# A change to a kernel

A Trainium2 kernel in raw Bass. Each change is traced through the code before it is run; then its result is given, and at the end why.

## The inputs

From the reference program:

~~~python
D_MODEL = 2048
BATCH = 1
SEQ = 256
DEPTH = 1
BRANCH_W = D_MODEL // 2
N_BRANCHES = 3
CONV_A_WIDTH = 31
ATT_PATTERNS = ((128, 1), (512, 4), (2048, 16))
ATT_GROUPS = len(ATT_PATTERNS)
ATT_HEADS = 8
ATT_HEAD_DIM = BRANCH_W // ATT_HEADS
ATT_W = ATT_GROUPS * ATT_HEADS * ATT_HEAD_DIM
ATT_BLOCK = 128
CONV_C_WIDTH = 3
OFF_Q = 2 * BRANCH_W
OFF_K = OFF_Q + ATT_W
OFF_V = OFF_K + ATT_W
OFF_C = OFF_V + ATT_W
OFF_G = OFF_C + 3 * BRANCH_W
N_IN = OFF_G + N_BRANCHES * D_MODEL
MOE_EXPERTS = 64
MOE_TOPK = 8
MOE_GROUPS = 8
MOE_TOPK_GROUPS = 4
MOE_FFN = D_MODEL // 8
MOE_SHARED_FFN = MOE_FFN
MOE_ROUTED_SCALE = 2.5
MOE_BLOCK = 128
LN_EPS = 1e-5
NEG_INF = -1e30
kernel_name = "hybrid_gated_conformer_dilated_shortconv_moe"
_drawn_inputs = setup_inputs
def setup_inputs(seed: int = 0) -> dict:
    key = jax.random.key(seed)
    ks = jax.random.split(key, 21)
    L, D, F = DEPTH, D_MODEL, MOE_FFN
    beta = (8.0 * DEPTH) ** -0.25
    def nrm(k, shape, scale):
        return jax.random.normal(k, shape, jnp.float32) * scale
    return {
        "x": nrm(ks[0], (BATCH, SEQ, D), 1.0),
        "w_in": nrm(ks[1], (L, D, N_IN), D ** -0.5),
        "conv_a_w": nrm(ks[2], (L, CONV_A_WIDTH, BRANCH_W), CONV_A_WIDTH ** -0.5),
        "conv_a_b": nrm(ks[3], (L, BRANCH_W), 0.01),
        "ln_a_g": 1.0 + nrm(ks[4], (L, BRANCH_W), 0.01),
        "ln_a_b": nrm(ks[5], (L, BRANCH_W), 0.01),
        "conv_c_w": nrm(ks[6], (L, CONV_C_WIDTH, BRANCH_W), CONV_C_WIDTH ** -0.5),
        "w_branch": nrm(ks[7], (L, N_BRANCHES, BRANCH_W, D), BRANCH_W ** -0.5),
        "w_out": nrm(ks[8], (L, D, D), D ** -0.5 * beta),
        "ln1_g": 1.0 + nrm(ks[9], (L, D), 0.01),
        "ln1_b": nrm(ks[10], (L, D), 0.01),
        "router_w": nrm(ks[11], (L, D, MOE_EXPERTS), D ** -0.5),
        "router_bias": nrm(ks[12], (L, MOE_EXPERTS), 0.01),
        "w_gate": nrm(ks[13], (L, MOE_EXPERTS, D, F), D ** -0.5),
        "w_up": nrm(ks[14], (L, MOE_EXPERTS, D, F), D ** -0.5),
        "w_down": nrm(ks[15], (L, MOE_EXPERTS, F, D), F ** -0.5 * beta),
        "ws_gate": nrm(ks[16], (L, D, MOE_SHARED_FFN), D ** -0.5),
        "ws_up": nrm(ks[17], (L, D, MOE_SHARED_FFN), D ** -0.5),
        "ws_down": nrm(ks[18], (L, MOE_SHARED_FFN, D), MOE_SHARED_FFN ** -0.5 * beta),
        "ln2_g": 1.0 + nrm(ks[19], (L, D), 0.01),
        "ln2_b": nrm(ks[20], (L, D), 0.01),
    }
def setup_inputs(seed=0):
    import zlib
    import numpy as np
    out = dict(_drawn_inputs(seed))
    spreads = {}
    factors = {'conv_a_b': 3.419, 'ln_a_g': 4.488, 'ln_a_b': 10.77, 'ln2_g': 33.893, 'ln2_b': 33.377}
    for name, (base, spread) in spreads.items():
        noise = np.random.default_rng([zlib.crc32(name.encode()), seed]).standard_normal(out[name].shape)
        drawn = base * np.exp(spread * noise) if base else spread * noise
        out[name] = __import__('jax').numpy.asarray(drawn.astype(out[name].dtype))
    for name, factor in factors.items():
        out[name] = (out[name] * factor).astype(out[name].dtype)
    return out
~~~

## The kernel

This version passes the check below. Parts that the changes do not touch are left out, as marked.

~~~python
from contextlib import ExitStack
import concourse.bass as bass
from concourse import mybir
P = 128
F32 = mybir.dt.float32
F32R = mybir.dt.float32r
I32 = mybir.dt.int32
U32 = mybir.dt.uint32
ACT = mybir.ActivationFunctionType
ALU = mybir.AluOpType
AX_X = mybir.AxisListType.X
KB = 1024
# ... lines 13 to 25 left out
RING = 6
class Unit:
    def __init__(self, base, length, i, j):
        self.n = base + length * i + j
        self.ring = j % 4
# ... lines 31 to 35 left out
        self.first = isinstance(i, int) and base + length * i + j < 4
        self.first_bank = isinstance(i, int) and base + length * i + j < 2
def build(nc, x, w_in, conv_a_w, conv_a_b, ln_a_g, ln_a_b, conv_c_w, w_branch, w_out, ln1_g, ln1_b,
# ... lines 39 to 53 left out
    E = w_gate.shape[1]
# ... lines 55 to 66 left out
    with ctx:
        base0 = -(-nc.sbuf_base // 32) * 32
        def at(name, shape, dt, kb):
            return nc.alloc_sbuf_tensor_at(name, shape, dt, offset=base0 + int(kb * KB))
        def sem(name):
            return ctx.enter_context(nc.semaphore(name))
# ... lines 73 to 112 left out
        rstd = tiny[:, 16:18]
        w_sum = tiny[:, 18:20]
        w_rcp = tiny[:, 20:22]
        tok_no = tiny[:, 22:24]
        chunk_sum = tiny[:, 24:32].rearrange("p (a c) -> p a c", a=2)
        squares = tiny[:, 32:34]
        minus_mean = tiny[:, 34:36]
        row_total = tiny[:, 36:38]
        eps = tiny[:, 38:39]
        w_last = at("w_last", [P, 2, 2, 2048], F32R, 160)
        merged_hi = at("merged_hi", [P, KT, TOK], F32R, 96)
        merged_lo = at("merged_lo", [P, KT, TOK], F32R, 112)
        acc = at("acc", [P, TT, D], F32, 144)
        ln_g = at("ln_g", [P, D], F32, 128)
        ln_b = at("ln_b", [P, D], F32, 136)
        ring = [at(f"ring{r}", [P, 2, 2048], F32, 16 * r) for r in range(RING)]
        h_hi = at("h_hi", [P, TT, D], F32R, 96)
        h_lo = at("h_lo", [P, TT, D], F32R, 112)
        h_turn = at("h_turn", [P, TT, D], F32, 176)
        y_hi = [at(f"y_hi{r}", [P, D], F32R, 128 + 8 * r) for r in range(2)]
# ... lines 133 to 139 stand in the diff
        ln2_gt = at("ln2_gt", [P, D], F32, 136)
        ln2_bt = at("ln2_bt", [P, D], F32, 184)
        centred = at("centred", [P, TT, D], F32, 160)
        square = at("square", [P, D], F32, 112)
        choice = at("choice", [P, TT, E], F32, 192)
        scores = at("scores", [P, TT, E], F32, 192.5)
        chosen = at("chosen", [P, TT, E], F32, 193)
        slot_of = at("slot_of", [P, TT, E], F32, 193.5)
        weight = at("weight", [P, TT, E], F32, 194)
        iota_slot = at("iota_slot", [P, TOK + SLOTS], F32, 194.5)
        bias_b = at("bias_b", [P, E], F32, 195.75)
        extra = at("extra", [P, E], F32, 195.75)
        job_ends = at("job_ends", [P, E], F32, 196)
        over_row = at("over_row", [P, E], F32, 196.25)
        count_of = at("count_of", [P, E], F32, 196.5)
        job_n = at("job_n", [P, 2, MAX_JOBS], F32, 196.75)
        job_expert = at("job_expert", [P, MAX_JOBS], I32, 197)
        job_first = at("job_first", [P, MAX_JOBS], I32, 197.125)
        quad_w = at("quad_w", [P, TT, 2, 4], F32R, 197.25)
        slot_w = at("slot_w", [P, 2], F32, 197.3125)
# ... lines 160 to 174 left out
        before = at("before", [P, P], F32, 205.75)
# ... lines 176 to 203 left out
        s_x = [sem(f"s_x{tt}") for tt in range(TT)]
        s_par, s_const, s_residue, s_turned, s_xhi, s_xlo = map(sem, (
            "s_par", "s_const", "s_residue", "s_turned", "s_xhi", "s_xlo"))
        s_raw = [sem(f"s_raw{r}") for r in range(2)]
        s_raw_first, s_hi_first, s_lo_first = map(sem, ("s_raw_first", "s_hi_first", "s_lo_first"))
        s_hi, s_lo, s_mm = map(sem, ("s_hi", "s_lo", "s_mm"))
        s_ev = [sem(f"s_ev{r}") for r in range(2)]
        s_scored, s_masked, s_exp, s_norm, s_pturn, s_pt, s_av, s_att = map(sem, (
            "s_scored", "s_masked", "s_exp", "s_norm", "s_pturn", "s_pt", "s_av", "s_att"))
        s_asig, s_glu, s_conv, s_asum, s_acent, s_asq, s_avar, s_astd, s_anorm, s_aout, s_apart = map(sem, (
            "s_asig", "s_glu", "s_conv", "s_asum", "s_acent", "s_asq", "s_avar", "s_astd", "s_anorm", "s_aout", "s_apart"))
        s_main, s_wmain, s_summed, s_gsig, s_chsum, s_cbsum, s_wsum, s_osum = map(sem, (
            "s_main", "s_wmain", "s_summed", "s_gsig", "s_chsum", "s_cbsum", "s_wsum", "s_osum"))
        s_ctap, s_gated, s_added, s_brhi, s_brlo, s_mhi, s_mlo = map(sem, (
            "s_ctap", "s_gated", "s_added", "s_brhi", "s_brlo", "s_mhi", "s_mlo"))
        s_xr, s_lnp, s_var, s_std, s_scaled = map(sem, (
            "s_xr", "s_lnp", "s_var", "s_std", "s_scaled"))
        s_hturn, s_tokact, s_tokdve, s_hhi, s_hlo, s_rw, s_logit, s_score, s_chosen, s_count, s_counted, s_tab, s_bias = map(
            sem, ("s_hturn", "s_tokact", "s_tokdve", "s_hhi", "s_hlo", "s_rw", "s_logit", "s_score", "s_chosen", "s_count",
                  "s_counted", "s_tab", "s_bias"))
        s_tokturn, s_shgu, s_shsig, s_shhid, s_shturn, s_shht, s_shd, s_shacc = map(sem, (
# ... lines 225 to 231 stand in the diff
            "s_spread", "s_spreadt", "s_yhi", "s_ylo", "s_comb", "s_acc"))
        s_ln2p, s_done, s_turned_par, s_par_t, s_jobs, s_jobsel = map(sem, (
            "s_ln2p", "s_done", "s_turned_par", "s_par_t", "s_jobs", "s_jobsel"))
        s_stats, s_eps, s_rowchunk, s_yhic, s_yloc, s_mean, s_square, s_root, s_again, s_jobdone = map(sem, (
            "s_stats", "s_eps", "s_rowchunk", "s_yhic", "s_yloc", "s_mean", "s_square", "s_root", "s_again", "s_jobdone"))
        s_out = [sem(f"s_out{tt}") for tt in range(TT)]
        s_shifted = [sem(f"s_shifted{tt}") for tt in range(TT)]
        s_pool, s_dve = map(sem, ("s_pool", "s_dve"))
        def seg(name, n, length, base):
            return {"name": name, "n": n, "len": length, "base": base, "unroll": name in ("aval", "cc")}
        segs, units = [], 0
        for name, n, length in (("qk0", 6, 4), ("v0", 3, 4), ("aval", CT // 4, 4), ("agate", CT // 4, 4),
                                ("qk1", 6, 4), ("v1", 3, 4), ("cc", CT // 4, 4), ("ch", CT // 4, 4),
                                ("cb", CT // 4, 4), ("gb", 6, 12), ("out", KT // 4, 4)):
            segs.append(seg(name, n, length, units))
            units += n * length
        at_seg = {s["name"]: s for s in segs}
        BASE_OUT = at_seg["out"]["base"]
        def chunk(name, i, c):
            if name in ("qk0", "v0", "qk1", "v1"):
                first = {"qk": 0, "v0": 6, "v1": 6}[name if name in ("v0", "v1") else "qk"]
                col = OFF_Q + first * C + i * C + int(name[-1]) * (C // 2) + c * 256
            elif name == "aval":
                col = i * 512 + c * 256
            elif name == "agate":
                col = C + i * 512 + c * 256
            elif name in ("cb", "cc", "ch"):
                col = OFF_C + ("cb", "cc", "ch").index(name) * C + i * 512 + c * 256
            elif name == "gb" and c < 4:
                col = OFF_G + i * (D // 2) + c * 256
            elif name == "gb":
                return w_branch_v[:, bass.ds((i // 2) * CT, CT), bass.ds((i % 2) * (D // 2) + (c - 4) * 512, 512)]
            else:
                return w_out_v[:, :, bass.ds(i * 512 + c * 256, 256)]
            return w_in_v[:, :, bass.ds(col, 256)]
# ... lines 267 to 272 left out
        def tiles(ring, u, w):
            return ring[:, u.ring, :].rearrange("p (t c) -> p t c", t=CT if w else KT)
        def is_first_unit(u):
            return isinstance(u.n, int) and u.n == 0
        def in_first_pair(u):
            return isinstance(u.n, int) and u.n < 2
        def in_last_pair(u):
            return isinstance(u.n, int) and u.n >= units - 2
# ... lines 281 to 304 left out
        def stream(eng, per_unit, evacuate, after, evicts_first=()):
            prev = None
            for s in segs:
                def body(i, s=s, prev=prev):
                    for j in range(s["len"]):
                        u = Unit(s["base"], s["len"], i, j)
                        late = isinstance(i, int) and i == 0 and (s["name"], j) in evicts_first
                        if not late:
                            per_unit(s["name"], i, j, u)
                        if j >= 3:
                            if s["name"] == "out" and isinstance(i, int) and i == LAST_OUT:
# ... lines 316 to 318 left out
                        elif s["name"] == "out" and isinstance(i, int) and i == LAST_OUT and j >= 1:
                            pass
                        elif not (isinstance(i, int) and i == 0):
                            jj = s["len"] + j - 3
                            evacuate(s["name"], i - 1, jj, Unit(s["base"], s["len"], i - 1, jj))
                        elif prev is not None:
# ... lines 325 to 328 left out
                        after(s["name"], i, j)
                body(0)
                if s["unroll"]:
                    for i in range(1, s["n"]):
                        body(i)
                elif s["name"] == "out":
                    with eng.Fori(1, s["n"] - 1) as i:
                        body(i)
                    body(s["n"] - 1)
                else:
                    with eng.Fori(1, s["n"]) as i:
                        body(i)
                prev = s
        LAST_OUT = KT // 4 - 1
        last_order = (0, 2, 1, 3)
        PAIRS = E // 2
        QUAD_SHARED = 5
        def unit_number(p, j, extra):
            return 6 * p + j + extra
        def unit_slot(j, extra):
# ... lines 349 to 356 stand in the diff
                body(q, 0)
            shared_down()
            with eng.Fori(QUAD_SHARED, QUADS - 1) as q:
                body(q, 1)
            body(QUADS - 1, 1)
        def is_first(q):
            return isinstance(q, int) and q == 0
        def is_last(q):
            return isinstance(q, int) and q == QUADS - 1
        def job_count(eng):
            eng.wait_ge(s_jobs, 1)
            return eng.value_load(jobs[0:1, 0:1], min_val=0, max_val=MAX_JOBS)
        def evacuated(eng, name):
            for r in range(2):
                eng.wait_ge(s_ev[r], at_seg[name]["base"] // 2)
        def for_more_jobs(eng, n_jobs, job, then=None):
            with eng.If(n_jobs > 2):
                with eng.Fori(1, MAX_JOBS // 2) as i:
                    with eng.If(n_jobs > 2 * i):
                        job(i)
# ... lines 377 to 389 left out
        def _(sp):
            for tt in range(TT):
                sp.dma_start(x_rows[:, tt, :], x2[tt * P:(tt + 1) * P, :]).then_inc(s_x[tt], 16)
            def load_parameters():
                row = 0
                for v, k in ((conv_a_w[0, 0:16], 16), (conv_a_w[0, 16:TAPS_A], TAPS_A - 16), (conv_a_b, 1), (ln_a_g, 1),
                             (ln_a_b, 1), (conv_c_w[0], TAPS_C)):
                    sp.dma_start(par_rows[row:row + k, :], v).then_inc(s_par, 16)
                    row += k
            for s in segs:
                def body(i, s=s):
                    for c in range(s["len"] // 2):
                        u = Unit(s["base"], s["len"], i, 2 * c)
                        if is_first_unit(u):
                            whole = raw[u.raw][:, :].rearrange("p (t c) -> p t c", t=KT)
                            for h, landed in enumerate((s_raw_first, s_raw[u.raw])):
                                part = slice(h * (KT // 2), (h + 1) * (KT // 2))
                                sp.dma_start(whole[:, part, :], chunk(s["name"], i, c)[:, part, :]).then_inc(landed, 16)
                            continue
                        if not u.first:
                            sp.wait_ge(s_lo, u.n - 2)
                        if s["name"] == "gb" and c >= 4:
                            dst = raw[u.raw][:, :].rearrange("p (t c) -> p t c", t=CT)
                        else:
                            dst = raw[u.raw][:, :].rearrange("p (t c) -> p t c", t=KT)
                        sp.dma_start(dst, chunk(s["name"], i, c)).then_inc(s_raw[u.raw], 16)
                body(0)
                if s["name"] == "qk0":
                    load_parameters()
                with sp.Fori(1, s["n"]) as i:
                    body(i)
            for n, v in enumerate((sh_gate_v, sh_up_v)):
                sp.wait_ge(s_lo, units - 2 + 2 * n)
                sp.dma_start(ring[n][:, :, :].rearrange("p a m -> p (a m)"),
                             v[0:1, :, :].rearrange("e p m -> (e p) m")).then_inc(s_w[n], 16)
            sp.wait_ge(s_mm, units)
            def pair_source(j, e):
                if j < 4:
                    return (gate_v, up_v)[j // 2][e, :, bass.ds(j % 2 * 2048, 2048)]
                return down_v[e, :, bass.ds(j - 4, 1), :].rearrange("e p t c -> e p (t c)")
            def load_quad(q, extra):
# ... lines 431 to 442 stand in the diff
                            f = n - RING + 1
                            if f == 0:
# ... lines 445 to 452 stand in the diff
            quads(sp, load_quad, load_shared_down)
            def load_job(i):
                e = [sp.value_load(job_expert[0:1, bass.ds(2 * i + a, 1)], min_val=0, max_val=E - 1) for a in range(2)]
                for j in range(6):
                    sp.wait_ge(s_unit, unit_number(PAIRS + i, j, 1) - RING + 1)
                    r = unit_slot(j, 1)
                    for a in range(2):
                        sp.dma_start(ring[r][:, a, :], pair_source(j, bass.ds(e[a], 1)).rearrange("e p m -> (e p) m")
                                     ).then_inc(s_jobw[r], 16)
            n_jobs = job_count(sp)
            load_job(0)
            for_more_jobs(sp, n_jobs, load_job)
            for tt in range(TT):
                for half in range(2):
                    cols = slice(half * (D // 2), (half + 1) * (D // 2))
                    sp.wait_ge(s_out[tt], half + 1)
                    sp.dma_start(out2[tt * P:(tt + 1) * P, cols], acc[:, tt, cols]).then_inc(s_done, 16)
            sp.wait_ge(s_done, 16 * 4)
        @block.gpsimd
        def _(pool):
# ... lines 473 to 497 left out
            def add_branch(i, k):
                w = 4 * i + k
                pool.wait_ge(s_gated, w + 1)
                if not (isinstance(w, int) and w == 0):
                    pool.wait_ge(s_added, w)
                m = merged[:, bass.ds((i % 2) * CT + 2 * k, 2), :]
# ... lines 504 to 526 left out
        def _(act):
# ... lines 528 to 548 left out
            def evacuate(name, i, j, u):
                main = ps_proj[u.bank][:, 0:TOK]
                if name in ("qk0", "qk1"):
                    both = q_k[:, bass.ds(i, 1), j, :]
                    act.wait_ge(s_mm, u.n + 1)
                    nc.scalar.activation(both.rearrange("p a c -> p (a c)"), main, ACT.Copy).then_inc(s_main, 1)
                elif name in ("v0", "v1"):
                    m = j // 2 * 2
                    dst = v_rows[:, bass.ds(i, 1), m:m + 2, j % 2, :].rearrange("p a h c -> p (a h) c")
# ... lines 558 to 560 left out
                elif name == "aval":
                    dst = a_pad[:, bass.ds(4 * i + j, 1), TAPS_A - 1:].rearrange("p a c -> p (a c)")
                    if j == 0 and isinstance(i, int):
# ... lines 564 to 566 left out
                elif name == "agate":
                    act.wait_ge(s_summed, 4 * i + j + 1)
                    nc.scalar.activation(a_sig[j % 2][:, :], a_sig[j % 2][:, :], ACT.Sigmoid).then_inc(s_asig, 1)
                elif name == "cc":
                    if j < 3 and isinstance(i, int) and i == 0:
                        act.wait_ge(s_conv, CT * (TAPS_A - 1) + j + 1)
                    elif j == 3 and isinstance(i, int) and i == 0:
                        act.wait_ge(s_conv, CT * TAPS_A)
                    dst = c_pad[:, bass.ds(4 * i + j, 1), TAPS_C - 1:].rearrange("p a c -> p (a c)")
                    act.wait_ge(s_mm, u.n + 1)
                    nc.scalar.activation(dst, main, ACT.Copy).then_inc(s_main, 1)
                elif name == "gb" and j < 8:
                    act.wait_ge(s_summed, CT * (i + 1) + j + 1)
                    nc.scalar.activation(gates[:, j, :], gates[:, j, :], ACT.Sigmoid).then_inc(s_gsig, 1)
                elif name == "gb":
                    w = 4 * i + j - 8
                    if not (isinstance(w, int) and w < 2):
# ... lines 584 to 614 left out
            def after(name, i, j):
                first = isinstance(i, int) and i == 0
# ... lines 617 to 632 left out
                if name == "gb" and j == 6:
# ... lines 634 to 636 left out
                    nc.scalar.activation(branch_hi[:, :, :],
                                         branch[:, bass.ds(i // 2, 1), :, :].rearrange("p n t c -> p (n t) c"),
# ... lines 639 to 658 left out
            def round_rows(tt):
                act.wait_ge(s_hturn, tt + 1)
                nc.scalar.activation(h_hi[:, tt, :], h_turn[:, tt, :], ACT.Copy).then_inc(s_hhi, 1)
            root(0)
            for n in range(3):
                take_tokens(n)
            root(1)
            take_tokens(3)
            turn_rows(0)
            round_rows(0)
            turn_rows(1)
            for n in (4, 6):
                take_tokens(n)
            act.wait_ge(s_logit, 1)
            nc.scalar.activation(scores[:, :, :], swing[0][:, 0:TT * E].rearrange("p (a e) -> p a e", a=TT),
                                 ACT.Sigmoid).then_inc(s_score, 1)
            round_rows(1)
            def take_gathered(q, first, banks):
                for t in range(first, first + 4):
                    act.wait_ge(s_gathered, 8 * q + t + 1)
# ... lines 679 to 686 stand in the diff
                act.wait_ge(s_hturned, p + 1)
                nc.scalar.activation(ht[:, :, :], swing[0][:, 0:F].rearrange("p (f c) -> p f c", f=FT),
                                     ACT.Copy).then_inc(s_ht, 1)
            def take_spread(n):
                act.wait_ge(s_spread, n + 1)
# ... lines 692 to 698 stand in the diff
            for tt in range(TT):
                act.wait_ge(s_unit if tt else s_shgu, tt + 1)
                nc.scalar.activation(sh_hidden[tt][:, :], ps_proj[tt][:, 0:F], ACT.Silu).then_inc(s_shsig, 1)
            take_gathered(0, 0, first_banks)
            act.wait_ge(s_shturn, 1)
            for f in range(FT):
                nc.scalar.activation(sh_ht[f][:, :], swing[0][:, f * TOK:(f + 1) * TOK], ACT.Copy).then_inc(s_shht, 1)
            take_gathered(0, 4, first_banks)
            for tt in range(TT):
                act.wait_ge(s_tokturn, 4 * (tt + 1))
                nc.scalar.activation(acc[:, tt, :], acc[:, tt, :], ACT.Copy, scale=ALPHA).then_inc(s_scaled, 1)
            def quad(q, extra):
                silu(2 * q, 0, extra)
                if is_first(q):
                    take_spread(q)
                take_hidden(2 * q)
                if not is_first(q):
                    take_spread(q)
                take_rows(2 * q, 0, extra)
                silu(2 * q + 1, 1, extra)
# ... lines 719 to 721 left out
                take_rows(2 * q + 1, 1, extra)
# ... lines 723 to 730 left out
            for c in range(4):
                if c < 3:
                    act.wait_ge(s_rowchunk, c + 1)
                else:
                    act.wait_ge(s_unit, unit_number(PAIRS + 1, 0, 1))
                nc.scalar.activation(y_hi[0][:, c * 512:(c + 1) * 512], y_bank[c], ACT.Copy).then_inc(s_yhic, 1)
            def one_job(i):
# ... lines 738 to 744 left out
                act.wait_ge(s_unit, unit_number(PAIRS + i + 1, 0, 1))
# ... lines 746 to 758 left out
        def _(dve):
# ... lines 760 to 792 left out
            def evacuate(name, i, j, u):
                last = name == "out" and isinstance(i, int) and i == LAST_OUT
# ... lines 795 to 798 left out
                if name in ("qk0", "qk1"):
                    both = q_k[:, bass.ds(i, 1), j, :].rearrange("p a c -> p (a c)")
                    dve.wait_ge(s_main, mains(name, i, j))
                    nc.vector.tensor_tensor(both, rest, both, ALU.add).then_inc(s_ev[u.bank], 1)
                elif name in ("v0", "v1"):
                    m = j // 2 * 2
                    dst = v_rows[:, bass.ds(i, 1), m:m + 2, j % 2, :].rearrange("p a h c -> p (a h) c")
# ... lines 806 to 808 left out
                elif name == "aval":
                    dst = a_pad[:, bass.ds(4 * i + j, 1), TAPS_A - 1:].rearrange("p a c -> p (a c)")
                    dve.wait_ge(s_main, mains(name, i, j))
                    nc.vector.tensor_tensor(dst, rest, dst, ALU.add).then_inc(s_ev[u.bank], 1)
                elif name == "agate":
                    n = 4 * i + j
                    if not (isinstance(n, int) and n < 2):
# ... lines 816 to 819 left out
                elif name == "cc":
                    dst = c_pad[:, bass.ds(4 * i + j, 1), TAPS_C - 1:].rearrange("p a c -> p (a c)")
                    dve.wait_ge(s_main, mains(name, i, j))
                    nc.vector.tensor_tensor(dst, rest, dst, ALU.add).then_inc(s_ev[u.bank], 1)
                elif name == "ch":
                    n = 4 * i + j
                    if j == 0 and isinstance(i, int):
# ... lines 827 to 829 left out
                    y = branch[:, 2, bass.ds(n, 1), :].rearrange("p a c -> p (a c)")
                    nc.vector.tensor_reduce(y, both_sums, AX_X, ALU.add).then_inc(s_ev[u.bank], 1)
                    dve.wait_ge(s_ev[u.bank], u.bank_count + 1)
                    dst = c_pad[:, bass.ds(n, 1), TAPS_C - 1:].rearrange("p a c -> p (a c)")
                    nc.vector.tensor_tensor(dst, y, dst, ALU.mult).then_inc(s_chsum, 1)
                    dve.wait_ge(s_chsum, n + 1)
                    for k in range(TAPS_C):
                        v = c_pad[:, bass.ds(n, 1), k:k + TOK].rearrange("p a c -> p (a c)")
                        w = par[:, bass.ds(n, 1), TAPS_A + 3 + k:TAPS_A + 4 + k].rearrange("p a c -> p (a c)")
# ... lines 839 to 844 left out
                elif name == "cb":
                    n = 4 * i + j
                    if j == 0 and isinstance(i, int):
                        dve.wait_ge(s_att, 4 * HALF)
                    elif not (isinstance(n, int) and n < 2):
                        dve.wait_ge(s_cbsum, n - 1)
                    y = branch[:, 2, bass.ds(n, 1), :].rearrange("p a c -> p (a c)")
# ... lines 852 to 854 left out
                elif name == "out":
                    if isinstance(i, int) and i == 0 and j == 0:
                        dve.wait_ge(s_xr, 16)
                    cols = acc[:, j % 2, bass.ds(512 * i + 2 * P * (j // 2), 2 * P)]
# ... lines 859 to 868 left out
                    elif not last and j == 3:
                        for r in range(2):
                            dve.wait_ge(s_ev[r], u.bank_count + 1)
                        for tt in range(TT):
                            nc.vector.bn_stats(stats[:, tt, bass.ds(i, 1), :].rearrange("p a b -> p (a b)"),
                                               acc[:, tt, bass.ds(512 * i, 512)]).then_inc(s_stats, 1)
                elif not wide(name, j):
                    if j == 0 and not (isinstance(i, int) and i == 0):
                        dve.wait_ge(s_gated, 4 * i)
                    elif j == 0:
# ... lines 879 to 915 left out
            def conv_tap(tap, const):
# ... lines 917 to 921 left out
                for c in range(CT):
                    v = a_pad[:, c, bass.ds(tap, TOK)]
                    w = par[:, c, bass.ds(tap, 1)]
# ... lines 925 to 930 left out
            def after(name, i, j):
                first = isinstance(i, int) and i == 0
# ... lines 933 to 976 left out
                if name == "gb" and j == 6:
                    dve.wait_ge(s_brhi, i + 1)
                    nc.vector.tensor_tensor(branch_lo[:, :, :],
                                            branch[:, bass.ds(i // 2, 1), :, :].rearrange("p n t c -> p (n t) c"),
# ... lines 981 to 1062 left out
            def count_jobs():
                dve.wait_ge(s_counted, 1)
                step(nc.vector.tensor_scalar(extra[:, :], count_of[:, :], float(SLOTS), None, ALU.is_gt))
                for b in range(2, BLOCKS):
                    step(nc.vector.tensor_scalar(over_row[:, :], count_of[:, :], float(b * SLOTS), None, ALU.is_gt))
                    step(nc.vector.tensor_tensor(extra[:, :], extra[:, :], over_row[:, :], ALU.add))
                step(nc.vector.tensor_tensor_scan(job_ends[:, :], ones[:, 0:E], extra[:, :], 0.0, ALU.mult, ALU.add))
            def job_tables():
                numbers = iota_slot[:, 0:MAX_JOBS]
                step(nc.vector.tensor_tensor(job_table[:, :, :], job_ends[:, :].unsqueeze(1).to_broadcast([P, MAX_JOBS, E]),
                                             numbers.unsqueeze(2).to_broadcast([P, MAX_JOBS, E]), ALU.is_le))
                step(nc.vector.tensor_reduce(job_n[:, 0, :], job_table[:, :, :], AX_X, ALU.add))
                step(nc.vector.tensor_tensor(job_table[:, :, :], job_table[:, :, :],
                                             extra[:, :].unsqueeze(1).to_broadcast([P, MAX_JOBS, E]), ALU.mult))
                step(nc.vector.tensor_reduce(job_n[:, 1, :], job_table[:, :, :], AX_X, ALU.add))
                step(nc.vector.tensor_scalar(job_expert[:, :], job_n[:, 0, :], float(E - 1), None, ALU.min))
                step(nc.vector.tensor_tensor(job_n[:, 1, :], numbers, job_n[:, 1, :], ALU.subtract))
                step(nc.vector.tensor_scalar(job_n[:, 1, :], job_n[:, 1, :], 1.0, float(SLOTS), ALU.add, ALU.mult))
                step(nc.vector.tensor_scalar(job_n[:, 1, :], job_n[:, 1, :], float((BLOCKS - 1) * SLOTS), None, ALU.min))
                step(nc.vector.tensor_scalar(job_n[:, 0, :], job_n[:, 0, :], float(E), float(TOK), ALU.is_ge, ALU.mult))
                step(nc.vector.tensor_tensor(job_first[:, :], job_n[:, 1, :], job_n[:, 0, :], ALU.max))
                nc.vector.tensor_copy(jobs[:, :], job_ends[:, E - 1:E]).then_inc(s_jobs, 1)
            def select_quad(q, turned):
                if turned:
                    dve.wait_ge(s_spread, q)
                w = weight[:, :, bass.ds(4 * q, 4)]
                nc.vector.tensor_copy(quad_w[:, :, 0, :], w).then_inc(s_select, 1)
                for tt in range(TT):
                    nc.vector.tensor_tensor(select[:, tt, :].rearrange("p (a s) -> p a s", a=4),
                                            slot_of[:, tt, bass.ds(4 * q, 4)].unsqueeze(2).to_broadcast([P, 4, SLOTS]),
# ... lines 1093 to 1105 left out
            def product(p, k):
                dve.wait_ge(s_sig, p + 1)
                if not (isinstance(p, int) and p == 0):
# ... lines 1109 to 1123 left out
            def select_job(i):
                dve.wait_ge(s_spread, QUADS + i)
                for a in range(2):
                    e = dve.value_load(job_expert[0:1, bass.ds(2 * i + a, 1)], min_val=0, max_val=E - 1)
                    first = dve.value_load(job_first[0:1, bass.ds(2 * i + a, 1)], min_val=0, max_val=TOK)
                    for tt in range(TT):
                        nc.vector.tensor_scalar(select[:, tt, a * SLOTS:(a + 1) * SLOTS],
                                                iota_slot[:, bass.ds(first, SLOTS)],
                                                slot_of[:, tt, bass.ds(e, 1)], None, ALU.is_equal).then_inc(s_jobsel, 1)
                    nc.vector.tensor_copy(quad_w[:, :, 0, a:a + 1], weight[:, :, bass.ds(e, 1)]).then_inc(s_jobsel, 1)
                    dve.wait_ge(s_jobsel, 8 * i + 4 * a + 3)
                    nc.vector.tensor_tensor(quad_w[:, :, 1, a:a + 1], weight[:, :, bass.ds(e, 1)],
                                            quad_w[:, :, 0, a:a + 1].bitcast(F32), ALU.subtract).then_inc(s_jobsel, 1)
            weights_of_tokens()
            select_quad(0, False)
            leave_rows(1)
            for tt in range(TT):
                dve.wait_ge(s_shsig, tt + 1)
                nc.vector.tensor_tensor(sh_hidden[tt][:, :], ps_proj[tt][:, F:2 * F], sh_hidden[tt][:, :],
                                        ALU.mult).then_inc(s_shhid, 1)
            weights_of_slots(0, swing[1])
            def add_shared():
                dve.wait_ge(s_acc, 8 * (QUAD_SHARED - 1))
                for n in range(8):
                    if n < 7:
                        dve.wait_ge(s_shd, n + 1)
                    else:
                        dve.wait_ge(s_unit, unit_number(2 * QUAD_SHARED, 0, 1))
                    cols = acc[:, n // 4, n % 4 * 512:(n % 4 + 1) * 512]
                    nc.vector.tensor_tensor(cols, shared_bank[n], cols, ALU.add).then_inc(s_shacc, 1)
                dve.wait_ge(s_shacc, 8)
            def quad(q, extra):
                dve.wait_ge(s_slotw, 4 * (q + 1))
                product(2 * q, 0)
                if is_first(q):
                    count_jobs()
                    job_tables()
                else:
                    dve.wait_ge(s_scaled, 2)
                    if not (isinstance(q, int) and q == 1):
                        dve.wait_ge(s_acc, 8 * (q - 1))
                    add_up(8 * (q - 1), 0, rows_banks)
                    add_up(8 * (q - 1), 1, rows_banks)
                if is_last(q):
                    select_job(0)
                else:
                    select_quad(q + 1, True)
                take_rows(2 * q, 0)
                product(2 * q + 1, 1)
                weights_of_slots(q + 1, swing[0])
                take_rows(2 * q + 1, 1)
            quads(dve, quad, add_shared)
            n_jobs = job_count(dve)
            dve.wait_ge(s_slotw, 4 * (QUADS + 1))
            product(PAIRS, 0)
            dve.wait_ge(s_acc, 8 * (QUADS - 1))
            for tt in range(TT):
                add_up(8 * (QUADS - 1), tt, rows_banks)
            nc.vector.memset(eps, LN_EPS).then_inc(s_eps, 1)
            for c in range(4):
                dve.wait_ge(s_yhic, c + 1)
                cols = slice(c * 512, (c + 1) * 512)
                nc.vector.tensor_tensor(y_lo[0][:, cols], y_bank[c], y_hi[0][:, cols].bitcast(F32),
                                        ALU.subtract).then_inc(s_yloc, 1)
            dve.wait_ge(s_acc, 8 * QUADS)
            for tt in range(TT):
                for c in range(4):
                    n = 4 * tt + c
                    cols = acc[:, tt, c * 512:(c + 1) * 512]
                    dve.wait_ge(s_comb, 8 * QUADS + n + 1)
                    nc.vector.tensor_tensor_reduce(cols, last_bank[n % 4], cols, 1.0, 0.0, ALU.add, ALU.add,
# ... lines 1195 to 1235 left out
        def _(pe):
# ... lines 1237 to 1268 left out
            def multiply(name, i, j, u):
# ... lines 1270 to 1278 left out
                elif name in ("aval", "cc") and i == 0 and j < 2:
                    pe.wait_ge(s_ev[u.bank], u.bank_count - 1)
                elif not u.first_bank:
# ... lines 1282 to 1298 left out
                elif by_pair(name):
                    hi = w_hi[:, u.ring - 1:u.ring + 1, :].rearrange("p r (t c) -> p r t c", t=KT)
                    both = w_both[:, :, u.ring - 1:u.ring + 1, :].rearrange("p a r (t c) -> p a r t c", t=KT)
                    m_hi, m_lo = (merged_hi, merged_lo) if name == "out" else (x_hi, x_lo)
                    parts = ((0, KT, None),)
                    if name == "out" and j == 1 and isinstance(i, int):
# ... lines 1305 to 1422 left out
            def logits(tt):
                for t in range(KT):
                    if t % 4 == 0 and tt == 0:
                        pe.wait_ge(s_tokact, t // 4 + 1)
                    elif t % 4 == 0:
# ... lines 1428 to 1431 left out
            def shared_in(n, tt):
                w = ring[n][:, :, :].rearrange("p a m -> p (a m)")
# ... lines 1434 to 1442 left out
            pe.wait_ge(s_w[0], 16)
# ... lines 1444 to 1448 left out
            shared_in(0, 1).then_inc(s_unit, 1)
# ... lines 1450 to 1457 left out
            pe.wait_ge(s_w[1], 16)
            shared_in(1, 0).then_inc(s_shgu, 1)
            shared_in(1, 1).then_inc(s_unit, 1)
# ... lines 1461 to 1486 left out
            pe.wait_ge(s_xt, 4)
            gather_part(0, 4, 1, first_banks)
            pe.wait_ge(s_shht, 2)
            gather_part(0, 5, 3, first_banks)
            pe.wait_ge(s_xt, 7)
            slot_weights(swing[1])
            def shared_down():
                pe.wait_ge(s_w[0], 16 * unit_loads(2 * QUAD_SHARED, 0, 0))
                pe.wait_ge(s_xt, 8 * (QUAD_SHARED + 1))
                pe.wait_ge(s_hidden, 2 * QUAD_SHARED)
                for n in range(8):
                    tt, cols = n // 4, slice(n % 4 * 512, (n % 4 + 1) * 512)
                    if n == 3:
                        pe.wait_ge(s_slotw, 4 * (QUAD_SHARED + 1))
                    elif n == 4:
                        pe.wait_ge(s_yhi, 4 * QUAD_SHARED)
                        pe.wait_ge(s_ylo, 4 * QUAD_SHARED)
                    for f in range(FT):
                        ins = pe.matmul(shared_bank[n], sh_ht[f][:, tt * P:(tt + 1) * P], ring[0][:, f, cols],
                                        start=(f == 0), stop=(f == FT - 1))
# ... lines 1507 to 1521 stand in the diff
                    ins = pe.transpose(swing[0][:, f * P:(f + 1) * P], hidden[:, f * P:(f + 1) * P], ident[:, :])
                ins.then_inc(s_hturned, 1)
            def turn_select(k, tt, bank):
                return pe.transpose(bank[:, k * TOK + tt * P:k * TOK + (tt + 1) * P],
                                    select[:, tt, k * P:(k + 1) * P].bitcast(F32), ident[:, :])
            def turn_selects(bank):
                for k in range(2):
                    for tt in range(TT):
                        ins = turn_select(k, tt, bank)
# ... lines 1531 to 1540 stand in the diff
                for c in range(4):
                    for a in range(2):
                        ins = pe.matmul(y_bank[c][a * SLOTS:(a + 1) * SLOTS, :], ht[:, f, a * SLOTS:(a + 1) * SLOTS],
# ... lines 1544 to 1550 stand in the diff
                    if 4 * tt + c >= 2:
                        pe.wait_ge(s_acc, u - 1)
                    i = 0
                    for k in range(pairs):
                        for y in (y_hi[k], y_lo[k]):
                            ins = pe.matmul(banks[4 * tt + c], spread_t[:, k, tt * P:(tt + 1) * P], y[:, c * 512:(c + 1) * 512],
                                            start=(i == 0), stop=(i == 2 * pairs - 1))
                            i += 1
                    ins.then_inc(s_comb, 1)
            def quad(q, extra):
                p = 2 * q
                pe.wait_ge(s_xt, 8 * (q + 1))
                if extra:
                    pe.wait_ge(s_shacc, 8)
# ... lines 1565 to 1574 stand in the diff
                    pe.wait_ge(s_ylo, 2 * p)
                    combine(8 * (q - 1), 0, 2, rows_banks)
                if is_first(q):
                    pe.wait_ge(s_slotw, 4)
                    turn_selects(swing[1])
                turn_hidden(p)
                if not is_first(q):
                    combine(8 * (q - 1), 1, 2, rows_banks)
# ... lines 1583 to 1589 stand in the diff
                    pe.wait_ge(s_acc, 8 * q)
                for j in range(4):
                    gate_up(p, j, 1, extra, s_w[unit_slot(j, extra)], 16 * unit_loads(p, j, extra))
                if is_last(q):
                    pe.wait_ge(s_jobsel, 8)
                else:
                    pe.wait_ge(s_select, 4 * (q + 2))
                if is_first(q):
                    pe.wait_ge(s_spreadt, 1)
                gather_part(q + 1, 0, 4, quad_banks)
                pe.wait_ge(s_spreadt, q + 1)
                turn_hidden(p)
                gather_part(q + 1, 4, 4, quad_banks)
                pe.wait_ge(s_ht, p + 1)
                slot_weights(swing[0])
                for j in (4, 5):
                    down(p, j, extra, s_w[unit_slot(j, extra)], 16 * unit_loads(p, j, extra))
            quads(pe, quad, shared_down)
            n_jobs = job_count(pe)
            pe.wait_ge(s_xt, 8 * (QUADS + 1))
            pe.wait_ge(s_hidden, PAIRS - 1)
            for j in range(4):
                gate_up(PAIRS, j, 0, 1, s_jobw[unit_slot(j, 1)], 32)
# ... lines 1613 to 1622 left out
            for j in (4, 5):
                down(PAIRS, j, 1, s_jobw[unit_slot(j, 1)], 32, True)
# ... lines 1625 to 1636 left out
            def one_job(i):
# ... lines 1638 to 1658 left out
                for j in range(4):
                    gate_up(p, j, 0, 1, s_jobw[unit_slot(j, 1)], 32 * (i + 1))
                pe.wait_ge(s_slotw, 4 * (QUADS + 1) + 2 * i)
                turn_hidden(p)
                for j in (4, 5):
                    down(p, j, 1, s_jobw[unit_slot(j, 1)], 32 * (i + 1), more=True)
# ... lines 1665 to 1691 left out
~~~

## The check

Each version is built for the chip and then run in the instruction-level simulator with its race detector on. The run must end, and the outputs must be finite and agree with the reference within bounds. A version can fail by a data race, a semaphore race, a deadlock, NaN or inf, wrong values, a read of memory that it has not written, or a refusal by the build. The simulator fills memory that was never written with NaN and refuses most reads of bytes that still belong to an earlier tile.

## Change 1, to the kernel above

~~~diff
--- before.py
+++ after.py
@@ -133,7 +133,7 @@
         y_lo = [at(f"y_lo{r}", [P, D], F32R, 176 + 8 * r) for r in range(2)]
         sh_ht = [at(f"sh_ht{f}", [P, TOK], F32, kb) for f, kb in ((0, 192), (1, 197.5))]
         sh_hidden = [at(f"sh_hidden{r}", [P, F], F32, 203.5 + r) for r in range(2)]
-        first_gates = [at("first_gate0", [P, 2, 2048], F32, 128), at("first_gate1", [P, 2, 2048], F32, 176)]
+        first_downs = [at("first_down0", [P, 2, 2048], F32, 128), at("first_down1", [P, 2, 2048], F32, 176)]
         rw = at("rw", [P, KT, E], F32, 198.5)
         job_table = at("job_table", [P, MAX_JOBS, E], F32, 136)
         xt = at("xt", [P, KT, TOK], F32, 160)
@@ -225,7 +225,8 @@
             "s_tokturn", "s_shgu", "s_shsig", "s_shhid", "s_shturn", "s_shht", "s_shd", "s_shacc"))
         s_w = [sem(f"s_w{r}") for r in range(RING)]
         s_jobw = [sem(f"s_jobw{r}") for r in range(RING)]
-        s_first_gate = [sem(f"s_first_gate{j}") for j in range(2)]
+        s_first_down = [sem(f"s_first_down{j}") for j in range(2)]
+        s_first_rows = sem("s_first_rows")
         s_unit, s_select, s_gathered, s_xt, s_wmm, s_slotw, s_sig, s_hidden, s_hturned, s_ht = map(sem, (
             "s_unit", "s_select", "s_gathered", "s_xt", "s_wmm", "s_slotw", "s_sig", "s_hidden", "s_hturned", "s_ht"))
         s_spread, s_spreadt, s_yhi, s_ylo, s_comb, s_acc = map(sem, (
@@ -349,8 +350,12 @@
             return (j + extra) % RING
         def unit_loads(p, j, extra):
             return p + (j + extra) // RING + 1
-        def is_first_gate(p, j):
-            return isinstance(p, int) and p == 0 and j < 2
+        def is_first_pair(p):
+            return isinstance(p, int) and p == 0
+        def slot_and_loads(p, j, extra):
+            if is_first_pair(p):
+                return j + 2, 1
+            return unit_slot(j, extra), unit_loads(p, j, extra)
         def quads(eng, body, shared_down):
             body(0, 0)
             with eng.Fori(1, QUAD_SHARED) as q:
@@ -431,12 +436,12 @@
                 for k in range(2):
                     p = 2 * q + k
                     for j in range(6):
-                        if is_first_gate(p, j):
+                        if is_first_pair(p) and j >= 4:
                             continue
-                        n = unit_number(p, j, extra)
+                        n = j + 2 if is_first_pair(p) else unit_number(p, j, extra)
                         if not (isinstance(n, int) and n < RING):
                             sp.wait_ge(s_unit, n - RING + 1)
-                        r = unit_slot(j, extra)
+                        r = slot_and_loads(p, j, extra)[0]
                         sp.dma_start(ring[r][:, :, :], pair_source(j, bass.ds(2 * p, 2)).rearrange("e p m -> p e m")
                                      ).then_inc(s_w[r], 16)
                         if isinstance(n, int) and n in (RING - 1, RING):
@@ -445,8 +450,8 @@
                                 sp.wait_ge(s_shifted[1], 1)
                             else:
                                 sp.wait_ge(s_hlo, 2)
-                            sp.dma_start(first_gates[f][:, :, :], pair_source(f, bass.ds(0, 2)).rearrange("e p m -> p e m")
-                                         ).then_inc(s_first_gate[f], 16)
+                            sp.dma_start(first_downs[f][:, :, :], pair_source(4 + f, bass.ds(0, 2)).rearrange("e p m -> p e m")
+                                         ).then_inc(s_first_down[f], 16)
             def load_shared_down():
                 sp.wait_ge(s_unit, 12 * QUAD_SHARED - RING + 1)
                 sp.dma_start(ring[0][:, :, :], sh_down_v[0]).then_inc(s_w[0], 16)
@@ -679,8 +684,8 @@
                     nc.scalar.activation(xt[:, 2 * t:2 * t + 2, :].rearrange("p a c -> p (a c)"), banks[t],
                                          ACT.Copy).then_inc(s_xt, 1)
             def silu(p, k, extra):
-                act.wait_ge(s_unit, unit_number(p, 4, extra))
-                if not (isinstance(p, int) and p == 0):
+                act.wait_ge(s_unit, RING if is_first_pair(p) else unit_number(p, 4, extra))
+                if not is_first_pair(p):
                     act.wait_ge(s_hidden, p)
                 nc.scalar.activation(gate_sig[:, :], ps_proj[k][:, 0:F], ACT.Silu).then_inc(s_sig, 1)
             def take_hidden(p):
@@ -692,7 +697,10 @@
                 nc.scalar.activation(spread_t[:, :, :], swing[int(is_first(n))].rearrange("p (k c) -> p k c", k=2),
                                      ACT.Copy).then_inc(s_spreadt, 1)
             def take_rows(p, k, extra):
-                act.wait_ge(s_unit, unit_number(p + 1, 0, extra))
+                if is_first_pair(p):
+                    act.wait_ge(s_first_rows, 1)
+                else:
+                    act.wait_ge(s_unit, unit_number(p + 1, 0, extra))
                 for half in range(2):
                     nc.scalar.activation(y_hi[k][:, half * 1024:(half + 1) * 1024], y_half[half][:, :],
                                          ACT.Copy).then_inc(s_yhi, 1)
@@ -1507,15 +1515,14 @@
                     ins.then_inc(s_shd if n < 7 else s_unit, 1)
             def gate_up(p, j, k, extra, landed, count):
                 pe.wait_ge(landed, count)
-                w = first_gates[j] if is_first_gate(p, j) else ring[unit_slot(j, extra)]
+                w = ring[slot_and_loads(p, j, extra)[0]]
                 for t in range(KT // 2):
                     for a in range(2):
                         ins = pe.matmul(ps_proj[k][a * SLOTS:(a + 1) * SLOTS, j // 2 * F:(j // 2 + 1) * F],
                                         xt[:, j % 2 * (KT // 2) + t, (2 * k + a) * SLOTS:(2 * k + a + 1) * SLOTS],
                                         w[:, a, t * F:(t + 1) * F], start=(j % 2 == 0 and t == 0),
                                         stop=(j % 2 == 1 and t == KT // 2 - 1))
-                if not is_first_gate(p, j):
-                    ins.then_inc(s_unit, 1)
+                ins.then_inc(s_unit, 1)
             def turn_hidden(p):
                 pe.wait_ge(s_hidden, p + 1)
                 for f in range(FT):
@@ -1531,10 +1538,10 @@
                 ins.then_inc(s_spread, 1)
             def down(p, j, extra, landed, count, by_chunk=False, more=False):
                 pe.wait_ge(landed, count)
-                w = ring[unit_slot(j, extra)]
+                w = first_downs[j - 4] if is_first_pair(p) else ring[unit_slot(j, extra)]
                 if j == 4:
                     pe.wait_ge(s_ht, p + 1)
-                    if not (isinstance(p, int) and p == 0):
+                    if not is_first_pair(p):
                         pe.wait_ge(s_yhi, 2 * (p - more))
                         pe.wait_ge(s_ylo, 2 * (p - more))
                 f = j - 4
@@ -1544,7 +1551,10 @@
                                         w[:, a, c * 512:(c + 1) * 512], start=(f == 0), stop=(f == FT - 1))
                     if by_chunk and j == 5 and c < 3:
                         ins.then_inc(s_rowchunk, 1)
-                ins.then_inc(s_unit, 1)
+                if not is_first_pair(p):
+                    ins.then_inc(s_unit, 1)
+                elif j == 5:
+                    ins.then_inc(s_first_rows, 1)
             def combine(n, tt, pairs, banks):
                 for c in range(4):
                     u = n + 4 * tt + c
@@ -1565,10 +1575,8 @@
                 if not is_first(q):
                     pe.wait_ge(s_hidden, p - 1)
                 for j in range(4):
-                    if is_first_gate(p, j):
-                        gate_up(p, j, 0, extra, s_first_gate[j], 16)
-                    else:
-                        gate_up(p, j, 0, extra, s_w[unit_slot(j, extra)], 16 * unit_loads(p, j, extra))
+                    slot, loads = slot_and_loads(p, j, extra)
+                    gate_up(p, j, 0, extra, s_w[slot], 16 * loads)
                 if not is_first(q):
                     pe.wait_ge(s_slotw, 4 * (q + 1))
                     pe.wait_ge(s_yhi, 2 * p)
@@ -1583,7 +1591,10 @@
                     pe.wait_ge(s_ht, p + 1)
                     turn_selects(swing[0])
                 for j in (4, 5):
-                    down(p, j, extra, s_w[unit_slot(j, extra)], 16 * unit_loads(p, j, extra))
+                    if is_first_pair(p):
+                        down(p, j, extra, s_first_down[j - 4], 16)
+                    else:
+                        down(p, j, extra, s_w[unit_slot(j, extra)], 16 * unit_loads(p, j, extra))
                 p = 2 * q + 1
                 if not is_first(q):
                     pe.wait_ge(s_hidden, p - 1)
~~~

### Trace

**Step 1. The diff, hunk by hunk.**
- Buffers: `first_gates` (two `[P, 2, 2048]` F32 tiles at 128 and 176 KB) become `first_downs`, at the same addresses.
- Semaphores: `s_first_gate[2]` becomes `s_first_down[2]`, and `s_first_rows` is added.
- Helpers: `is_first_pair(p)` and `slot_and_loads`, which gives slot `j + 2`, load 1 for pair 0.
- SP: pair 0 loads j = 0..3 into ring slots 2..5. The side loads now carry units 4 and 5 into `first_downs[f]`.
- ACT `silu`: pair 0 waits `s_unit >= RING`.
- ACT `take_rows`: pair 0 waits `s_first_rows >= 1`.
- PE `gate_up`: always reads the ring and always increments `s_unit`.
- PE `down`: pair 0 reads `first_downs[j - 4]`, skips `s_unit`, and increments `s_first_rows` at j = 5.
- PE `quad`: the waits follow the new slots.

**Step 2. Ring numbering.** Do slots and loads still agree?
- The shared gate and up matrices take `ring[0]` and `ring[1]`. `shared_in(0, 1)` and `shared_in(1, 1)` bring `s_unit` to 2.
- Pair 0 has n = 2, 3, 4, 5 for j = 0..3, in slots 2..5. PE waits `s_w[2..5] >= 16`.
- Pair 1 with extra 0 has n = 6..11 in slots 0..5, and `unit_loads(1, j, 0)` = 2, so PE waits 32. Slot 0 got the shared gate and then pair 1 j = 0. Slot 2 got pair 0 j = 0 and then pair 1 j = 2. Two loads each.
- Slot 2's reload has n = 8 and waits `s_unit >= 3`. The third increment is pair 0's j = 0 matmul, the reader of slot 2. Slot 5's reload has n = 11 and waits 6, which is pair 0's j = 3.

The numbering from n = 6 onward is what it was, so a middle pair and the last pair (extra 1) see no shift.

**Step 3. `s_unit` consumers.** Can a wait be missed or met early?
- PE increments give 2 + 4 = 6 after pair 0's gate and up, so `silu(0, 0, 0)` waiting for 6 is right. All of its PSUM inputs are complete, because matmuls complete in program order.
- `silu(1, 1, 0)` waits `unit_number(1, 4, 0)` = 10. Pair 1's four gate/up units bring 6 to 10.
- `take_rows(1, ...)` waits 12, which is after pair 1's j = 5.
- `take_rows(0, ...)` waits `s_first_rows >= 1`, incremented by the last matmul of j = 5. Its single increment has one waiter among the changed lines.

No count is short, and no cycle appears here.

**Step 4. SP order.** Does any load wait for work that needs a later load?
- `load_quad(0, 0)` issues n = 2..5. At n = 5 it has f = 0, waits `s_shifted[1] >= 1`, and issues unit 4 into `first_downs[0]`. Units 4 and 5 of pair 0 in the loop are skipped.
- Pair 1 j = 0 has n = 6 and waits `s_unit >= 1`. Then f = 1 waits `s_hlo >= 2` and issues unit 5 into `first_downs[1]`.
- PE needs these only at `down(0, 4/5)`, and both are queued before the n = 7 load.

Both waits are on norm and rounding stages that precede the quads, so there is no deadlock.

**Step 5. Shapes and operands.** `pair_source(4 + f, bass.ds(0, 2))` takes `down_v[e, :, bass.ds(j - 4, 1), :]`, giving [2, P, 2048] per expert pair, and after the rearrange [P, 2, 2048]. `down` reads `w[:, a, c * 512:(c + 1) * 512]`, inside 2048. The dtype is F32 as in the ring. The operand is legal and every byte is written before PE waits `s_first_down[j - 4] >= 16`.

**Step 6. Lifetime at 176..192 KB.** `first_downs[1]` shares bytes with `h_turn` and with `y_lo[0]`, `y_lo[1]`. The `s_hlo >= 2` wait places the DMA after the h_lo work that reads `h_turn`, as it did for the old tile. The first `y_lo[0]` write comes in DVE `take_rows(0, 0)`, whose body is left out; its data come from `y_half`, which ACT reads only after `s_first_rows`. Nothing printed contradicts an order there.

**Step 7. Lifetime at 128..144 KB against `y_hi`.** `y_hi[0]` is 128..136 and `y_hi[1]` is 136..144. ACT writes `y_hi[0]` after `s_first_rows >= 1`, which follows every read of `first_downs[0]` on PE. `y_hi[1]` is written after `s_unit >= 12`. Both are closed by those waits.

**Step 8. The other tenant of 136 KB.** `job_table = at("job_table", [P, MAX_JOBS, E], F32, 136)`. Its size follows from the layout: `job_expert` at 197 and `job_first` at 197.125 leave 128 bytes, and `job_n` at 196.75 holds 2 x MAX_JOBS floats in 256 bytes up to 197, so MAX_JOBS is up to 32. With E = 64 the table reaches 32 x 64 x 4 = 8192 bytes, 136..144 KB. `first_downs[0]` covers 128..144, and its half `[:, 1, :]` is exactly 136..144. A smaller MAX_JOBS would still start at 136 and overlap.

When is the table written? DVE `quad(0)` runs `product(0, 0)`, then `count_jobs()`, then `job_tables()`, whose first instruction writes `job_table[:, :, :]`.

With the old tile, `first_gates[0]` was finished by then: `product` waits `s_sig >= 1`, which follows `silu`, which follows all of pair 0's gate/up matmuls. With the new tile, `first_downs[0]` is read by `down(0, 4)`. On PE that comes after `turn_hidden(0)` (needing `s_hidden >= 1` from DVE's product), then `s_ht >= 1`, then the transposes of the selects. So the read becomes possible only after `product(0, 0)`, exactly when DVE continues into the job steps.

**Step 9. Is there any edge between them?**
- DVE to PE: PE waits `s_first_down[0]` and `s_ht >= 1`. `s_ht` comes from ACT after `s_hturned`, after `s_hidden`, which was incremented before `job_tables`. Nothing makes PE wait for the table's end. `s_jobs` is taken only after the quads.
- PE to DVE: `count_jobs` waits only `s_counted >= 1`; the `step` calls chain DVE with itself. DVE next meets pair 0's rows in `take_rows(0, 0)`, after `job_tables` and `select_quad(1, True)`. The diff adds no DVE wait on `s_first_rows`. The incrementer of `s_counted` is left out, but the diff adds no edge there, and it belongs to the routing counts rather than to the down product.
- DMA to DVE: the side load waits `s_shifted[1] >= 1`, and its landing is observed only by PE at `down`. The old gate load was ordered before DVE through gate_up, `s_unit`, silu and `s_sig`. That chain no longer carries this tile.

So the DVE write of the table conflicts both with the DMA write and with PE's read of the second expert's down weights. If the DMA landed early, as is likely, the table overwrites expert 1's f = 0 weights before or while PE reads them.

**Step 10. Remaining places.** `ln2_gt` at 136 and `ln2_bt` at 184 are final-norm parameters; their load lines are left out. aside, one more semaphore brings the printed list to roughly 135.

**Step 11. Weighing.** Ring slots, load counts, `s_unit` thresholds and SP order hold. The extended lifetime of the 128 KB tile does not: `job_tables()` writes 136..144 KB with no order against the `first_downs[0]` DMA or against `down(0, 4)`. The accesses are unordered on every schedule, so the race detector should report this before the output comparison could show wrong values. The forecast is a data race.

Verdict before the run: it fails with a data race (chance of passing: 4 in 100).

### Result

The version read memory that it had not written, or went out of bounds.

~~~text
RuntimeError: Attempt to read data for sbuf tensor first_down0_107 (id: 64) accessed memory that's potentially conflicting with
  - job_table_110 (line 70, 
~~~

## Trying a fix

Steps 8 and 9 found it: first_down0_107 (id: 64) is `first_downs[0]`, and job_table_110 shares 136 to 144 KB; line 70 is the allocation in `at`, where the message is cut. `job_tables()` must wait for `s_first_rows`. No other printed tenant shows the slip.

~~~diff
--- before.py
+++ after.py
@@ -1166,4 +1166,5 @@
                 if is_first(q):
                     count_jobs()
+                    dve.wait_ge(s_first_rows, 1)
                     job_tables()
                 else:
~~~

The wait puts the table's writes after `down(0, 5)`, hence after both reads of `first_downs[0]` and its DMA. A deadlock is the new risk, but that product needs from DVE only `product(0, 0)` and earlier work. `y_hi[1]` is written after `product(1, 1)`, so after the table. `s_first_rows` rises once, so its second waiter adds no count hazard. Left-out tenants of 176 to 192 KB could still hide a fault. Chance of passing: 88 in 100.

The patched version passed the check.

The run confirms that making `job_tables()` wait for `s_first_rows` removes the refused read and deadlocks nothing; the patched version was not run on a chip. It cures the fault, giving up the overlap of the job tables with pair 0's down product. "`job_tables()` must wait for `s_first_rows`" is too strong: the table needs order only after `down(0, 4)`, which alone reads `first_downs[0]`, and another edge could supply it. The try's "both reads" is also a miscount: `down(0, 4)` reads that tile in eight matmuls, four column chunks for each of two experts.

## Why change 1 failed

The rule is that a write to shared bytes must be ordered after the last access of their former tenant; the printed placements at 128 and 136 KB make these two tiles tenants of the same bytes. Before the change, `silu` and `s_sig` put the gate reads ahead of `product(0, 0)`, and so ahead of the table.

The missing order is a fault on a chip too: the Trainium skill's architecture page says engines run in parallel and synchronize only through semaphores. Where the table is written after the load has landed and before PE has read it, `down(0, 4)` would use corrupted weights (not run).

The trace in hindsight. Steps 8 and 9 found the real pair and the missing edge; step 11 chose the wrong report: "the race detector should report this before the output comparison could show wrong values". It assumed an unordered pair must surface as a race. Step 9 itself had the table overwriting the weights "before or while PE reads them", and the check states that the simulator "refuses most reads of bytes that still belong to an earlier tile". After `product(0, 0)` PE still had to pass the hidden transposes and ACT's `s_ht`, while the job steps waited only on `s_counted` and on DVE's own steps. Step 8 also misplaces the select transposes: for q = 0 the four of `turn_selects(swing[1])` come before `turn_hidden(p)`, and the `turn_selects(swing[0])` after `s_ht` belongs to the later quads. The missing edge is unaffected. A refused read by ownership was therefore the failure to weigh first. Which order the schedule takes is a matter of timing, so this could be judged likely, not certain.

Step 10 gives roughly 135 semaphores; the printed lists add up to 131, which changes nothing.

To carry over. When a side buffer is given to a later consumer, recheck every tile placed on its bytes against the new last read. If the other tile is likely written before that read, this checker can refuse the read by ownership rather than report a race, as it did here; weigh both.
